# A change to a kernel

A Trainium2 kernel in Tile for eight cores. Each change is traced through the code before it is run; then its result is given, and at the end why.

## The inputs

From the reference program:

~~~python
D_MODEL = 1024
BATCH = 1
SEQ = 2048
DEPTH = 1
SSM_WIDTH = 512
SSM_GROUP = 16
SSM_GROUPS = SSM_WIDTH // SSM_GROUP
SSM_STATE = 64
ATT_HEADS = 8
ATT_HEAD_DIM = 64
ATT_WIDTH = ATT_HEADS * ATT_HEAD_DIM
KV_LATENT = 128
IDX_HEADS = 4
IDX_HEAD_DIM = 64
TOPK_MAX = 256
Q_BLOCK = 128
FFN_HIDDEN = ((-(-8 * D_MODEL // 3) + 255) // 256) * 256
IN_SIZES = (SSM_WIDTH, ATT_WIDTH, KV_LATENT, IDX_HEADS * IDX_HEAD_DIM, IDX_HEAD_DIM, IDX_HEADS, D_MODEL, D_MODEL)
D_IN = sum(IN_SIZES)
EPS = 1e-6
kernel_name = "hybrid_s5_dsa_swiglu_adaln"
~~~

The reference program's inputs, by name, type and shape, before any split over the cores:

~~~text
x: bfloat16 [1, 2048, 1024]
c: bfloat16 [1, 1024]
w_mod: bfloat16 [1, 1024, 6144]
b_mod: bfloat16 [1, 6144]
norm1_g: bfloat16 [1, 1024]
w_in: bfloat16 [1, 1024, 3524]
ssm_a_re: bfloat16 [1, 32, 64]
ssm_a_im: bfloat16 [1, 32, 64]
ssm_log_dt: bfloat16 [1, 32]
ssm_b_re: bfloat16 [1, 32, 64, 16]
ssm_b_im: bfloat16 [1, 32, 64, 16]
ssm_c_re: bfloat16 [1, 32, 16, 64]
ssm_c_im: bfloat16 [1, 32, 16, 64]
ssm_d: bfloat16 [1, 512]
w_ssm_glu: bfloat16 [1, 512, 2048]
b_ssm_glu: bfloat16 [1, 2048]
kv_norm_g: bfloat16 [1, 128]
idx_k_norm_g: bfloat16 [1, 64]
w_uk: bfloat16 [1, 128, 8, 64]
w_uv: bfloat16 [1, 128, 8, 64]
w_attn_proj: bfloat16 [1, 512, 1024]
w_out: bfloat16 [1, 1024, 1024]
norm2_g: bfloat16 [1, 1024]
w_ffn_gate: bfloat16 [1, 1024, 2816]
w_ffn_up: bfloat16 [1, 1024, 2816]
w_ffn_down: bfloat16 [1, 2816, 1024]
final_g: bfloat16 [1024]
~~~

## The kernel

This version passes the check below. Parts that the changes do not touch are left out, as marked.

~~~python
import math
import numpy as np
import concourse.bass as bass
from concourse import mybir
from concourse.replica_groups import PhysicalAddress, get_dma_mask_from_physical, logical_to_physical_core_id
F32 = mybir.dt.float32
BF16 = mybir.dt.bfloat16
F16 = mybir.dt.float16
ACT = mybir.ActivationFunctionType
OP = mybir.AluOpType
AX = mybir.AxisListType
CORES = ("core_a", "core_b", "hbm")
GROUPS = [list(range(8))]
EPS = 1e-6
NEG = -1.0e30
MAGIC = 12582912.0
TWO_PI = 2.0 * math.pi
D, HID, TOPK = 1024, 2816, 256
C_XS, C_Q, C_IX, C_GA = 0, 512, 1024, 1476
N_IX = 452
SPAN = 2.0 ** 13
DELTA = SPAN * 2.0 ** -31
QS = 256.0
NEG_S = -3.0 * SPAN
NIT = 16
NST = 8
NITA = 15
RING = 6
NPRE = 4
def input_shard_spec():
    return {
        "w_mod": (None, None, CORES),
        "b_mod": (None, CORES),
    }
def kernel(tc, ins, outs):
    nc = tc.nc
    out = outs[0]
    vec, act, pool, pe, sp = nc.vector, nc.scalar, nc.gpsimd, nc.tensor, nc.sync
    import contextlib
    st = contextlib.ExitStack()
    with st:
        cst = st.enter_context(tc.sbuf_pool(name="cst", bufs=1))
        sml = st.enter_context(tc.sbuf_pool(name="sml", bufs=2))
        wk = st.enter_context(tc.sbuf_pool(name="wk", bufs=2))
        big = st.enter_context(tc.sbuf_pool(name="big", bufs=1))
        ring = st.enter_context(tc.sbuf_pool(name="ring", bufs=1))
        phase = contextlib.ExitStack()
        st.enter_context(phase)
        def newpool(name):
            phase.close()
            return phase.enter_context(tc.sbuf_pool(name=name, bufs=1, reuse_waits="tile"))
# ... lines 52 to 54 left out
        def T(shape, dt, name, p=cst, **kw):
            return p.tile(list(shape), dt, name=name, **kw)
        def mmps(name="mm"):
            return ps.tile([128, 512], F32, name=name, tag="mm")
        def allgather(dst, src, stream=None):
            with tc.collective(replica_groups=GROUPS, shared_outs=[dst], sems=1, stream=stream) as cc:
                (r,) = cc.sems
                n = len(src.shape) - 1
                f = " ".join("abcd"[:n])
                inc = cc.remote_dma_broadcast_einops(dst, src, remote_sem=r, repeat=f"R p {f} -> S p R {f}")
                cc.wait_inc(r, inc, acquire=[dst])
        def alltoall(dst, src, stream=None):
            with tc.collective(replica_groups=GROUPS, shared_outs=[dst], sems=1, stream=stream) as cc:
                (r,) = cc.sems
                inc = cc.remote_dma_broadcast_einops(
                    dst, src, remote_sem=r, rearrange="R (S c) f -> S (R c) f", sizes={"S": 8, "R": 8})
                cc.wait_inc(r, inc, acquire=[dst])
        ET = mybir.EngineType
# ... lines 73 to 87 left out
        def wview(name, c0=None, c1=None):
            v = ins[name][0]
            if c0 is not None:
                v = v[:, c0:c1]
            return v.rearrange("(k p) n -> p k n", p=128)
# ... lines 93 to 95 left out
        pool.memset(idf[:], 0.0)
        pool.affine_select(out=idf[:], in_=idf[:], compare_op=OP.not_equal, fill=1.0, base=0,
                           pattern=[[-1, 128]], channel_multiplier=1)
        mhalf = T([128, 8], F32, "mhalf")
# ... lines 100 to 109 left out
        def bcast(ap_1d, n, name):
            t = T([128, n], BF16, name)
            pool.dma_start(t[:], ap_1d.unsqueeze(0).broadcast_to([128, n]))
            return t
# ... lines 114 to 123 left out
        def rsqrt_pool(dst, src, w):
            pool.tensor_tensor(out=dst, in0=src, in1=mhalf[:, 0:w], op=OP.pow)
        tp = ps.tile([128, 512], BF16, name="tp", tag="mm")
# ... lines 127 to 130 left out
        vec.tensor_copy(cond2[:, :, 0], condf[:])
        vec.tensor_tensor(out=cond2[:, :, 1], in0=condf[:], in1=cond2[:, :, 0], op=OP.subtract)
        accA = T([128, 8, 128], F32, "accA", big)
        accB = T([128, 8, 256], F32, "accB", big, tag="accB")
# ... lines 135 to 140 left out
            vec.tensor_scalar(dst[:], ddB[:, :, 0:n], off, -DELTA, op0=OP.add, op1=OP.mult)
            vec.tensor_tensor(out=acc[:], in0=acc[:], in1=dst[:], op=OP.add)
        actc = T([128, 3], F32, "actc")
        vec.memset(actc[:, 2:3], -MAGIC)
        vec.memset(actc[:, 0:1], 0.25)
        vec.memset(actc[:, 1:2], MAGIC)
        cuts = (2.0 * TOPK - 1024 - 1.5, TOPK - 0.5)
        edges = (-7.5 * DELTA, 2048.5 * DELTA)
        nedge = T([128, 2], F32, "nedge")
        ncut = T([128, 1], F32, "ncut")
        cut4, edge4 = T([128, 4], F32, "cut4"), T([128, 4], F32, "edge4")
        for e in range(2):
            vec.memset(edge4[:, 2 * e:2 * e + 2], edges[e])
            for t in range(2):
                vec.memset(cut4[:, 2 * e + t:2 * e + t + 1], cuts[t])
        vec.memset(ncut[:], -cuts[0])
        for e in range(2):
            vec.memset(nedge[:, e:e + 1], -edges[e])
        pms = []
        for kh in range(2):
            pm = pl.tile([128, 1024], F32, name="pm", tag="pb")
            for i in range(6):
                for k in range(4 * kh, 4 * kh + 4):
                    pe.matmul(pm[:, 2 * i:2 * i + 2], lhsT=wmod[:, k, 128 * i:128 * i + 128], rhs=cond2[:, k, :],
                              start=(k % 4 == 0), stop=(k % 4 == 3))
            pms.append(pm[:, 0:12].rearrange("p (i t) -> p i t", t=2))
        tp2 = ps.tile([128, 512], BF16, name="tp2", tag="mm")
# ... lines 168 to 174 left out
        vec.tensor_tensor(out=m6[:, 1], in0=m6[:, 0], in1=pms[1], op=OP.add)
        vec.tensor_tensor(out=mod6[:], in0=m6[:, 1, :, 0], in1=pvec[:, 24:30], op=OP.add)
        vec.tensor_tensor(out=mod6[:], in0=mod6[:], in1=m6[:, 1, :, 1], op=OP.add)
# ... lines 178 to 189 left out
        def wtile(name, shape, view, after=None):
            t = T(shape, BF16, name, ring, tag="w", bufs=RING)
            if after is not None:
                vec.tensor_copy(t[:, 0, 0:1], after)
            sp.dma_start(t[:], view)
            return t
        pidg = pool.partition_id()
        def mine(name, pat):
            v = ins[name][0].rearrange("(g s) " + pat + " -> s g " + pat, s=8)
            return v[bass.ds(pidg, 1)].rearrange("o g " + pat + " -> (o g) " + pat)
# ... lines 200 to 222 left out
        vec.scalar_tensor_tensor(out=a1[:], in0=scale1, scalar=1.0, in1=pvec[:, 8:16], op0=OP.add, op1=OP.mult)
        gkm = T([128, 1], F32, "gkm")
        vec.tensor_reduce(out=gkm[:], in_=gk[:], axis=AX.X, op=OP.max, apply_absolute_value=True)
        uh = T([128, 8, 256], BF16, "uh", big)
        ul = T([128, 8, 256], BF16, "ul", er)
        pts_ = [pl.tile([128, 1024], F32, name="pix", tag="pb") for _ in range(2)]
        trs = {}
        def xtrans(k):
            tx = mmps("tx")
            for k2 in range(2):
                for t in range(2):
                    pe.transpose(tx[:, 256 * k2 + 128 * t:256 * k2 + 128 * t + 128], xn[:, t, 128 * (k + k2):128 * (k + k2) + 128], idf[:])
                trs[k + k2] = tx[:, 256 * k2:256 * k2 + 256]
        def proj(k):
            for t in range(2):
                for i, u in enumerate((uh, ul)):
                    pe.matmul(pts_[t][:, 0:N_IX], lhsT=u[:, k, 128 * t:128 * t + 128], rhs=wix[:, k, :],
                              start=(k == 0 and i == 0), stop=(k == 7 and i == 1))
# ... lines 241 to 257 left out
        svt = ps.tile([128, 512], BF16, name="svt", tag="mm")
# ... lines 259 to 261 left out
        def xs_proj(gp, g2):
            if g2 == 0:
                pxs.append(mmps("px"))
            g = 2 * gp + g2
            for k in range(8):
                pe.matmul(pxs[gp][:, 256 * g2:256 * g2 + 256], lhsT=wxs[:, k, 128 * g:128 * g + 128], rhs=uh[:, k, :], start=(k == 0), stop=(k == 7))
        def xs_copy(gp):
            act.copy(xst[:, 2 * gp:2 * gp + 2, :].rearrange("p a b -> p (a b)"), pxs[gp][:])
# ... lines 270 to 286 left out
        def inv_norm(t):
            vec.tensor_scalar(s8[:, t], s8[:, t], 1e-30, None, op0=OP.add)
            rsqrt_pool(r8[:, t], s8[:, t], 4)
        kth = ps.tile([128, 1024], F16, name="kth", tag="mm")
# ... lines 291 to 299 left out
        KT = T([128, 8, 256], F16, "KT", big, tag="KT")
# ... lines 301 to 304 left out
        cth = ps.tile([128, 1024], F16, name="cth", tag="mm")
# ... lines 306 to 319 left out
        def q_ops(t):
# ... lines 321 to 325 left out
            def tr(src, dst):
                th = ps.tile([128, 512], F16, name="thq", tag="mm")
                for h in range(4):
                    pe.transpose(th[:, 128 * h:128 * h + 128], src[:, h].rearrange("p a b -> p (a b)"), idh[:])
                return lambda: act.copy(dst[:, :, 128 * t:128 * t + 128], th[:].rearrange("p (h q) -> p h q", h=4))
# ... lines 331 to 347 left out
        vec.tensor_tensor(out=wa[:], in0=s8[:], in1=r8[:], op=OP.mult)
# ... lines 349 to 353 left out
        vec.tensor_reduce(out=wsum[:], in_=wa[:], axis=AX.X, op=OP.add, apply_absolute_value=True)
# ... lines 355 to 365 left out
        vec.scalar_tensor_tensor(out=a2[:], in0=scale2, scalar=1.0, in1=pvec[:, 16:24], op0=OP.add, op1=OP.mult)
# ... lines 367 to 376 left out
        def low_edge():
            vec.tensor_scalar(wn[:], wrow[:], 0.0, None, op0=OP.min)
            vec.tensor_reduce(out=lo[:], in_=wn[:], axis=AX.X, op=OP.add)
            vec.tensor_scalar(lo[:], lo[:], gkm[:, 0:1], 8.02 * QS, op0=OP.mult, op1=OP.mult)
            vec.tensor_scalar(L0[:], lo[:], -(2.0 ** -10) * SPAN, None, op0=OP.add)
            vec.tensor_scalar(H0[:], lo[:], (1.0 - 2.0 ** -10) * SPAN, None, op0=OP.add)
        md = newpool("md")
        def pt_(name, shape=(128, 4)):
            return T(list(shape), F32, name, md)
        def ptt(o, a, b, op):
            pool.tensor_tensor(out=o, in0=a, in1=b, op=op)
        def pts(o, a, s1, s2, o1, o2=None):
            if o2 is None:
                pool.tensor_scalar(o, a, s1, None, op0=o1)
            else:
                pool.tensor_scalar(o, a, s1, s2, op0=o1, op1=o2)
        are, aim = svec[:, 0:4], svec[:, 4:8]
# ... lines 394 to 413 left out
        NP = 9
# ... lines 415 to 419 left out
        def outer(o, v, w):
            ptt(o, v.unsqueeze(1).broadcast_to([128, 4, NP]), w.unsqueeze(2).broadcast_to([128, 4, NP]), OP.mult)
# ... lines 422 to 443 left out
        tiles = ((accA, 128, 1024), (accB, 256, 2048))
# ... lines 445 to 460 left out
        def tables():
            act.activation(mg[:], mg[:], ACT.Exp)
            act.activation(trg[:].rearrange("p a g n -> p (a g n)"), angf, ACT.Sin, scale=TWO_PI)
            act.activation(lb[:], lba[:], ACT.Sin, scale=TWO_PI)
# ... lines 465 to 467 left out
        def ctab(i):
            tcp = ps.tile([128, 512], BF16, name="tcp", tag="mm")
            pe.transpose(tcp[:, 0:64], crow[:, i].rearrange("p a b -> p (a b)"), idb[0:64, 0:64])
            act.copy(crt[:, i].rearrange("p g c -> p (g c)"), tcp[:, 0:64])
            act.mul(crn[:, i].rearrange("p g c -> p (g c)"), tcp[:, 0:64], -1.0)
# ... lines 473 to 492 left out
        jkA = T([128, 1024], BF16, "jkA", md, tag="rl", bufs=3)
        def tiny(name, w=1):
            return T([128, w], F32, name, sml, tag=name, bufs=2)
        def countA(neg_thr, c):
            act.activation(jkA[:], accs[0], ACT.Sign, bias=neg_thr, accum_out=c)
        cs2 = T([128, 2, 2], F32, "cs2", sml)
# ... lines 499 to 526 left out
        ptt(tq[:], lm1[:], aim, OP.mult)
        ptt(cim[:], cim[:], tq[:], OP.subtract)
        ptt(cim[:], cim[:], den[:], OP.mult)
        def bc16(a):
            return a.unsqueeze(2).broadcast_to([128, 4, 16])
# ... lines 532 to 535 left out
        ptt(tb[:], bi[:], bc16(cim[:]), OP.mult)
        ptt(bbr[:], bbr[:], tb[:], OP.subtract)
        ptt(bbi[:], bi[:], bc16(cre[:]), OP.mult)
        ptt(tb[:], br[:], bc16(cim[:]), OP.mult)
        ptt(bbi[:], bbi[:], tb[:], OP.add)
        WET = T([128, 4, 8, 16], BF16, "WET", md)
        WSWT = T([128, 4, 8, 16], BF16, "WSWT", md)
        WY = T([128, 4, 9, 16], BF16, "WY", md)
        WY2 = T([128, 4, 9, 16], BF16, "WY2", md)
        def pair(dst, n, terms, op):
            os_ = []
            for q, (kd, coef) in enumerate(terms):
                o = T([128, 4, 9, 16], F32, f"pr{q}", md, tag=f"pr{q}")
                ptt(o[:, :, 0:n, :], coef.unsqueeze(2).broadcast_to([128, 4, n, 16]),
                    trg[:, kd, :, 0:n].unsqueeze(3).broadcast_to([128, 4, n, 16]), OP.mult)
                os_.append(o[:, :, 0:n, :])
            ptt(dst[:], os_[0], os_[1], op)
        pair(WET, 8, ((0, bbr[:]), (1, bbi[:])), OP.subtract)
        X = T([128, 4, 256], BF16, "X", big, tag="X")
        alltoall(X[:].rearrange("p g j -> p (g j)"), xst[:].rearrange("p g j -> p (g j)"))
        pair(WSWT, 8, ((1, bbr[:]), (0, bbi[:])), OP.add)
        for hf in (0, 1):
            ptt(lng[:, hf], lng[:, hf], lnrs[hf][:], OP.subtract)
        pair(WY, 9, ((2, crt[:, 0]), (3, crt[:, 1])), OP.subtract)
        def f_cst():
            act.activation(cst_t[:], lng[:], ACT.Sin, scale=TWO_PI)
        CTt, STt = cst_t[:, 0], cst_t[:, 1]
        wide = T([128, 2048], F32, "wide", md)
        w16 = wide[:].bitcast(F16)
        y16, j16 = w16[:, 0:2048], w16[:, 2048:4096]
        def countB(thr, c):
            vec.tensor_scalar(j16, y16, thr, None, op0=OP.is_ge, op1=OP.add, accum_out=c)
        wukT = T([128, 4, 128], BF16, "wukT", md, tag="dgd")
        qT = T([128, 4, 256], F16, "qT", md, tag="zc")
        qlat = T([128, 8, 256], F16, "qlat", big)
        qlv = qlat[:].rearrange("p (a b) j -> p a b j", b=2)
        def f_wuk():
            tw = ps.tile([128, 512], BF16, name="tw", tag="mm")
            for hp in range(4):
                pe.transpose(tw[:, 128 * hp:128 * hp + 128], wuk[:, 128 * hp:128 * hp + 128], idb[:])
            act.copy(wukT[:].rearrange("p a b -> p (a b)"), tw[:])
        def f_q(gp):
            pq = mmps("pq")
            for g2 in range(2):
                hp = 2 * gp + g2
                for k in range(8):
                    pe.matmul(pq[:, 256 * g2:256 * g2 + 256], lhsT=wq[:, k, 128 * hp:128 * hp + 128], rhs=uh[:, k, :],
                              start=(k == 0), stop=(k == 7))
            act.copy(qT[:, 2 * gp:2 * gp + 2, :].rearrange("p a b -> p (a b)"), pq[:])
        def f_ql(h2, hh):
            pa = mmps("pqa")
            for i in range(2):
                hp = 2 * hh + i
                pe.matmul(pa[:, 256 * i:256 * i + 256], lhsT=wukT[64 * h2:64 * h2 + 64, hp, :],
                          rhs=qT[64 * h2:64 * h2 + 64, hp, :], start=True, stop=True)
            act.mul(qlv[:, 2 * hh:2 * hh + 2, h2, :], pa[:].rearrange("p (a j) -> p a j", a=2), 0.125)
        sga = T([128, 8, 256], BF16, "sga", big, tag="qhl")
        sgb = T([128, 8, 256], BF16, "sgb", big)
        def f_gate(i, fp):
            dst = (sga, sgb)[i // 2]
            pg = mmps("pg")
            for f2 in range(2):
                for k in range(8):
                    c0 = 128 * (2 * fp + f2)
                    pe.matmul(pg[:, 256 * f2:256 * f2 + 256], lhsT=wg[i][:, k, c0:c0 + 128], rhs=uh[:, k, :],
                              start=(k == 0), stop=(k == 7))
            f0 = 4 * (i % 2) + 2 * fp
            act.activation(dst[:, f0:f0 + 2, :].rearrange("p a b -> p (a b)"), pg[:], ACT.Sigmoid)
        gbc = T([128, 3, D], BF16, "gbc", big)
        mrow = T([24, 128], BF16, "mrow")
        def f_row():
            tpm = ps.tile([128, 512], BF16, name="tpm", tag="mm")
            pe.transpose(tpm[0:24, 0:128], m24[:], idb[:])
            act.copy(mrow[:], tpm[0:24, 0:128])
            scr = nc.dram_tensor("gate_rows", [3, D], BF16).ap()
            sp.dma_start(scr.rearrange("i (k p) -> (i k) p", p=128), mrow[:])
            sp.dma_start(gbc[:], scr.unsqueeze(0).broadcast_to([128, 3, D]))
        wes = {}
        def f_we(src, nm):
            dst = T([128, 4, 128], BF16, nm, md, tag="wsw" if nm == "WSW" else nm)
            wes[nm] = dst
            tt_ = ps.tile([128, 512], BF16, name="tt_", tag="mm")
            for g in range(4):
                pe.transpose(tt_[:, 128 * g:128 * g + 128], src[:, g].rearrange("p l c -> p (l c)"), idb[:])
            act.copy(dst[:].rearrange("p g m -> p (g m)"), tt_[:])
        ss = {}
        WT = T([128, 4, 128], BF16, "WT", md)
        def f_toep():
            fpad = T([128, 4, 240], BF16, "fpad", md)
            ypad = T([128, 4, 256], BF16, "ypad", md)
            ss["pads"] = (fpad, ypad)
            pair(WY2, 9, ((3, crn[:, 0]), (2, crn[:, 1])), OP.add)
            pool.memset(fpad[:], 0.0)
            pool.memset(ypad[:], 0.0)
            ss["dgd"] = dgd = T([128, 4, 128], BF16, "dgd", md, tag="dgd")
            for g in range(4):
                pts(dgd[:, g, :], idf[:], svec[:, 8 + g:9 + g], None, OP.mult)
            pool.tensor_copy(fpad[:, :, 112:128], WET[:, :, 7, :])
            pool.tensor_copy(ypad[:, :, 128:256], WY[:, :, 0:8, :].rearrange("p g l c -> p g (l c)"))
        def f_ptz():
            (fpad, ypad), dgd = ss["pads"], ss["dgd"]
            ptz = pl.tile([128, 1024], F32, name="ptz", tag="pb")
            for g in range(4):
                for l in range(8):
                    pe.matmul(ptz[:, 128 * g:128 * g + 128], lhsT=fpad[:, g, 112 - 16 * l:240 - 16 * l],
                              rhs=ypad[:, g, 128 - 16 * l:256 - 16 * l], start=(l == 0), stop=False)
                pe.matmul(ptz[:, 128 * g:128 * g + 128], lhsT=idb[:], rhs=dgd[:, g, :], start=False, stop=True)
            act.copy(WT[:].rearrange("p g m -> p (g m)"), ptz[:, 0:512])
        def f_ep(gp):
            if gp == 0:
                ss["Ep"] = T([128, 4, 256], F32, "Ep", md, tag="Ep")
                ss["Zs"] = T([128, 4, 256], F32, "Zs", md, tag="lnr")
                pool.memset(ss["Zs"][:, :, 0:1], 0.0)
            pe1, pe2 = mmps("pe1"), mmps("pe2")
            for g2 in range(2):
                g = 2 * gp + g2
                pe.matmul(pe1[:, 256 * g2:256 * g2 + 256], lhsT=wes["WE"][:, g, :], rhs=X[:, g, :], start=True, stop=True)
                pe.matmul(pe2[:, 256 * g2:256 * g2 + 256], lhsT=wes["WSW"][:, g, :], rhs=X[:, g, :], start=True, stop=True)
            sl = slice(2 * gp, 2 * gp + 2)
            t1 = T([128, 512], F32, "t1", md, tag="rl", bufs=3)
            ev = ss["Ep"][:, sl].rearrange("p a b -> p (a b)")
            vec.tensor_tensor(out=ev, in0=pe1[:], in1=CTt[:, sl].rearrange("p a b -> p (a b)"), op=OP.mult)
            vec.tensor_tensor(out=t1[:], in0=pe2[:], in1=STt[:, sl].rearrange("p a b -> p (a b)"), op=OP.mult)
            ptt(ev, ev, t1[:], OP.add)
        def f_zs(gp):
            Ep, Zs = ss["Ep"], ss["Zs"]
            for g in (2 * gp, 2 * gp + 1):
                vec.tensor_tensor_scan(out=Zs[:, g, 1:256], data0=m8[:, g:g + 1].broadcast_to([128, 255]), data1=Ep[:, g, 0:255],
                                       initial=0.0, op0=OP.mult, op1=OP.add)
            if gp == 0:
                ss["zc"] = T([128, 4, 256], BF16, "zc", md, tag="zc")
                ss["zsn"] = T([128, 4, 256], BF16, "zsn", md, tag="zsn")
                pool.memset(ss["zc"][:, :, 0:1], 0.0)
                pool.memset(ss["zsn"][:, :, 0:1], 0.0)
# ... lines 670 to 672 left out
        gy = T([128, 4, 256], BF16, "gy", big, tag="xst")
        def f_y(gp):
            py = mmps("py")
            for g2 in range(2):
                g = 2 * gp + g2
                o = py[:, 256 * g2:256 * g2 + 256]
                pe.matmul(o, lhsT=WT[:, g, :], rhs=X[:, g, :], start=True, stop=False)
                pe.matmul(o, lhsT=WY[:, g, 1:9, :].rearrange("p l c -> p (l c)"), rhs=ss["zc"][:, g, :], start=False, stop=False)
                pe.matmul(o, lhsT=WY2[:, g, 1:9, :].rearrange("p l c -> p (l c)"), rhs=ss["zsn"][:, g, :], start=False, stop=True)
            act.activation(gy[:, 2 * gp:2 * gp + 2, :].rearrange("p a b -> p (a b)"), py[:], ACT.Gelu_apprx_tanh)
        from functools import partial as P_
        fill = {0: [f_row, f_wuk, P_(f_q, 0)], 1: [P_(f_q, 1)], 2: [P_(f_we, WET, "WE"), P_(f_ql, 0, 0)],
                3: [P_(f_we, WSWT, "WSW"), P_(f_ql, 0, 1)], 4: [f_cst], 5: [P_(f_ql, 1, 0)], 6: [P_(f_ql, 1, 1), f_toep],
                7: [P_(f_ep, 0)], 8: [P_(f_ep, 1), P_(f_gate, 0, 0)], 9: [P_(f_gate, 0, 1)], 10: [P_(f_zs, 0), P_(f_gate, 1, 0)],
                11: [P_(f_zs, 1), P_(f_gate, 1, 1)], 12: [P_(f_gate, 2, 0), P_(f_gate, 2, 1)],
                13: [f_ptz, P_(f_gate, 3, 0)], 14: [P_(f_gate, 3, 1), P_(f_y, 0)], 15: [P_(f_y, 1)]}
        nw = T([128, NIT + 1], F32, "nw", sml, bufs=1)
        ttA = tiny("ttA")
        vec.tensor_copy(y16, accs[1])
        for e in range(2):
            countB(edges[e], cs2[:, e, 1:2])
        ge, mlo, mhi = (tiny(nm, 4) for nm in ("ge", "mlo", "mhi"))
        lo2, hi2, wd2 = (tiny(nm, 2) for nm in ("lo2", "hi2", "wd2"))
        csf = cs2[:].rearrange("p e t -> p (e t)")
        vec.tensor_tensor(out=ge[:], in0=csf, in1=cut4[:], op=OP.is_ge)
        vec.tensor_scalar(mlo[:], ge[:], -1.0, -NEG, op0=OP.add, op1=OP.mult)
        vec.tensor_scalar(mhi[:], ge[:], -NEG, None, op0=OP.mult)
        vec.tensor_tensor(out=mlo[:], in0=mlo[:], in1=edge4[:], op=OP.add)
        vec.tensor_tensor(out=mhi[:], in0=mhi[:], in1=edge4[:], op=OP.add)
        vec.tensor_tensor(out=lo2[:], in0=mlo[:, 0:2], in1=mlo[:, 2:4], op=OP.max)
        vec.tensor_tensor(out=hi2[:], in0=mhi[:, 0:2], in1=mhi[:, 2:4], op=OP.min)
        vec.tensor_tensor(out=lo2[:], in0=lo2[:], in1=L0[:], op=OP.max)
        vec.tensor_tensor(out=hi2[:], in0=hi2[:], in1=H0[:], op=OP.min)
        vec.tensor_tensor(out=wd2[:], in0=hi2[:], in1=lo2[:], op=OP.subtract)
        wts = [T([128, NIT + 1], F32, f"wt{t}", sml, bufs=1) for t in range(2)]
        for t in (1, 0):
            vec.tensor_scalar(wts[t][:], pw2[:], wd2[:, t:t + 1], 0.5, op0=OP.mult, op1=OP.mult)
        wt1 = wts[1]
        tt1 = tiny("ttB")
        vec.tensor_tensor(out=tt1[:], in0=lo2[:, 1:2], in1=wt1[:, 0:1], op=OP.add)
        vec.tensor_scalar(nw[:], wts[0][:], -1.0, None, op0=OP.mult)
        vec.tensor_scalar(ttA[:], lo2[:, 0:1], -1.0, nw[:, 0:1], op0=OP.mult, op1=OP.add)
        loB = None
        state = [[ttA, wts[0], None], [tt1[:], wt1]]
        itA = [0]
        def stepA():
            i = itA[0]
            itA[0] += 1
            nt = state[0][0]
            c = tiny("cA")
            countA(nt[:, 0:1], c[:])
            sg_ = tiny("sgA")
            act.activation(sg_[:], c[:], ACT.Sign, bias=ncut[:, 0:1])
            state[0][2] = sg_
            if i + 1 < NITA:
                n2 = tiny("ntA")
                act.activation(n2[:], sg_[:], ACT.Identity, scale=nw[:, i + 1:i + 2], bias=nt[:, 0:1])
                state[0][0] = n2
        for i in range(NIT):
            tt, wt = state[1]
            ib = i % NST
            ix = ib if ib == NST - 1 else ib + 1
            c = tiny("cB")
            countB(tt, c[:])
            dl = tiny("dlB")
            vec.tensor_scalar(dl[:], c[:], cuts[1], wt[:, ib:ib + 1], op0=OP.is_ge, op1=OP.mult)
            tn = tiny("ttB")
            vec.scalar_tensor_tensor(out=tn[:], in0=dl[:], scalar=wt[:, ix:ix + 1], in1=tt, op0=OP.subtract, op1=OP.add)
            state[1][0] = tn[:]
            if ib == NST - 1:
                th_ = tiny("thB")
                vec.tensor_scalar(th_[:], tn[:], wt[:, ib:ib + 1], None, op0=OP.add)
                if loB is None:
                    ta = tiny("taB")
                    vec.scalar_tensor_tensor(out=ta[:], in0=tn[:], scalar=-1.0, in1=th_[:], op0=OP.mult, op1=OP.max)
                    th_ = ta
                fz = tiny("fzB")
                vec.tensor_scalar(fz[:], th_[:], 2.0 ** -10, 2.0 ** -23, op0=OP.mult, op1=OP.add)
                l2 = tiny("l2B")
                if loB is None:
                    vec.tensor_tensor(out=l2[:], in0=tn[:], in1=fz[:], op=OP.subtract)
                else:
                    vec.scalar_tensor_tensor(out=l2[:], in0=tn[:], scalar=fz[:, 0:1], in1=loB, op0=OP.subtract, op1=OP.add)
                w2 = tiny("w2B")
                vec.scalar_tensor_tensor(out=w2[:], in0=fz[:], scalar=2.0, in1=wt[:, ib:ib + 1], op0=OP.mult, op1=OP.add)
                if i + 1 < NIT:
                    wt = T([128, NIT + 1], F32, "wtB", sml, bufs=1)
                    vec.tensor_scalar(wt[:], pw2[:], w2[:, 0:1], 0.5, op0=OP.mult, op1=OP.mult)
                    loB = l2[:]
                    vec.tensor_scalar(y16, accs[1], loB, None, op0=OP.subtract)
                    state[1] = [wt[:, 0:1], wt]
                else:
                    state[1] = [l2, w2]
            if i < NITA - 2:
                stepA()
            for fn in fill.get(i, ()):
                fn()
        mbA = T([128, 1024], BF16, "mbA", big)
        mbB = T([128, 2048], BF16, "mbB", big)
        mbs = (mbA, mbB)
        def finish(t):
            tot = 1024 * (t + 1)
            if t == 0:
                sgh = tiny("sgh")
                vec.tensor_scalar(sgh[:], state[0][2][:], -1.0, 0.5, op0=OP.add, op1=OP.mult)
                loA = tiny("loA")
                vec.scalar_tensor_tensor(out=loA[:], in0=sgh[:], scalar=state[0][1][:, NITA - 1:NITA], in1=state[0][0][:],
                                         op0=OP.mult, op1=OP.subtract)
                state[0] = [loA, state[0][1][:, NITA - 1:NITA]]
            lo, wd_ = state[t]
            nhi = tiny(f"nhi{t}")
            vec.tensor_scalar(nhi[:], lo[:], -1.0, wd_[:, 0:1], op0=OP.mult, op1=OP.subtract)
            hi = tiny(f"hi{t}")
            vec.tensor_tensor(out=hi[:], in0=lo[:], in1=wd_[:, 0:1], op=OP.add)
            low = tiny(f"low{t}")
            vec.scalar_tensor_tensor(out=low[:], in0=wd_[:, 0:1], scalar=-0.5, in1=lo[:], op0=OP.mult, op1=OP.add)
            c = tiny(f"ch{t}", t + 1)
            def counts():
                jk = jkA if t == 1 else T([128, 1024], BF16, "jkC", at, tag="hn", bufs=2)
                for i in range(t + 1):
                    act.activation(jk[:], accs[t][:, 1024 * i:1024 * i + 1024], ACT.Sign, bias=nhi[:, 0:1], accum_out=c[:, i:i + 1])
            if t == 1:
                counts()
            eng = (pool, vec)[t]
            y = wide if t == 1 else T([128, 1024], F32, "yA", big, tag="KT")
            eng.tensor_scalar(y[:], accs[t], hi[:, 0:1], NEG, op0=OP.is_ge, op1=OP.mult)
            eng.tensor_tensor(out=y[:], in0=y[:], in1=accs[t], op=OP.add)
            yield
            if t == 0:
                counts()
                yield
            v9 = tiny(f"v9{t}", 9)
            vec.memset(v9[:, 8:9], NEG)
            vec.max(out=v9[:, 0:8], in_=y[:])
            yield
            rk = tiny(f"rk{t}")
            vec.tensor_scalar(rk[:], c[:, 0:1], -1.0, 2.0 * TOPK - 2.5 - tot, op0=OP.mult, op1=OP.add)
            if t == 1:
                vec.tensor_tensor(out=rk[:], in0=rk[:], in1=c[:, 1:2], op=OP.subtract)
            vec.tensor_scalar(rk[:], rk[:], 16.0, None, op0=OP.min)
            yield
            oh = tiny(f"oh{t}", 9)
            vec.tensor_scalar(oh[:], idx9[:], rk[:, 0:1], None, op0=OP.subtract)
            yield
            vec.tensor_tensor(out=oh[:], in0=oh[:], in1=oh[:], op=OP.mult)
            yield
            vec.scalar_tensor_tensor(out=oh[:], in0=oh[:], scalar=1.0, in1=v9[:], op0=OP.is_lt, op1=OP.mult)
            yield
            thr = tiny(f"thr{t}")
            vec.tensor_reduce(out=thr[:], in_=oh[:], axis=AX.X, op=OP.add)
            yield
            vec.tensor_tensor(out=thr[:], in0=thr[:], in1=low[:], op=OP.max)
            vec.tensor_scalar(mbs[t][:], accs[t], thr[:, 0:1], NEG, op0=OP.is_lt, op1=OP.mult)
        warm = tiny("warm")
        act.activation(warm[:], mhalf[:, 0:1], ACT.Exp)
        finB = finish(1)
        next(finB)
        wglu = [wtile(f"wglu{i}", [128, 2, 2048], wview("w_ssm_glu")[:, 2 * i:2 * i + 2, :]) for i in range(2)]
        wap = wtile("wap", [128, 4, 1024], wview("w_attn_proj"))
        wo = [wtile(f"wo{i}", [128, 4, 1024], wview("w_out")[:, 4 * i:4 * i + 4, :]) for i in range(2)]
        GY = T([128, 4, 256], BF16, "GY", big, tag="X")
        alltoall(GY[:].rearrange("p g j -> p (g j)"), gy[:].rearrange("p g j -> p (g j)"))
        yss = T([128, 8, 256], BF16, "yss", big)
        hb = T([128, 8], F32, "hb")
        pool.tensor_scalar(hb[:], pvec[:, 38:46], 0.5, None, op0=OP.mult)
        def glu(f):
            pv = mmps("pv")
            for half in range(2):
                for g in range(4):
                    c0 = 1024 * half + 128 * f
                    pe.matmul(pv[:, 256 * half:256 * half + 256], lhsT=wglu[g // 2][:, g % 2, c0:c0 + 128], rhs=GY[:, g, :],
                              start=(g == 0), stop=(g == 3))
            sg = T([128, 256], F32, "sg", wk, tag="w", bufs=11)
            act.activation(sg[:], pv[:, 256:512], ACT.Tanh, scale=0.5, bias=hb[:, f:f + 1])
            sv = T([128, 256], F32, "sv", wk, tag="w", bufs=11)
            act.activation(sv[:], pv[:, 0:256], ACT.Identity, bias=pvec[:, 30 + f:31 + f])
            svs[f] = (sg, sv)
        svs = {}
        def glu_gate(f):
            sg, sv = svs.pop(f)
            pool.tensor_scalar(sg[:], sg[:], 0.5, 0.5, op0=OP.mult, op1=OP.add)
            pool.tensor_tensor(out=sv[:], in0=sg[:], in1=sv[:], op=OP.mult)
            pool.tensor_tensor(out=yss[:, f, :], in0=sv[:], in1=sga[:, f, :], op=OP.mult)
        def logits_half(n, hf):
            t, h = heads[n]
            w = (128, 256)[t]
            rsl = 512 // w
            pb = pl.tile([128, 1024], F32, name="pb", tag="pb")
            for q2 in range(2):
                r0 = (hf * 2 + q2) * rsl
                pe.matmul(pb[:, 512 * q2:512 * q2 + 512], lhsT=qlat[:, h, 128 * t:128 * t + 128],
                          rhs=cT[:, r0:r0 + rsl, 0:w], start=True, stop=True)
            hs[n].setdefault("pb", []).append(pb)
        heads = [(t, h) for t in (1, 0) for h in range(8)]
        hs = [{} for _ in heads]
        logits_half(0, 0)
        logits_half(0, 1)
        stepA()
        stepA()
        while itA[0] < NITA:
            stepA()
        for f in range(4):
            glu(f)
            glu_gate(f)
        for _ in finB:
            pass
        finA = finish(0)
        next(finA)
        for f in range(4, 8):
            glu(f)
        at = newpool("at")
        attT = T([128, 4, 256], BF16, "attT", big)
        pairs, oTs = {}, {}
        def a_mask(n):
            t, h = heads[n]
            ng = T([128, 2048], F32, "ng", at, tag="ng", bufs=2)
            m0 = -NEG
            for hf, pb in enumerate(hs[n]["pb"]):
                m1 = T([128, 1], F32, "m1", sml, tag="m1", bufs=6)
                vec.tensor_tensor_reduce(out=ng[:, 1024 * hf:1024 * hf + 1024], in0=pb[:], in1=mbs[t][:, 1024 * hf:1024 * hf + 1024],
                                         scale=-1.0, scalar=m0, op0=OP.add, op1=OP.min, accum_out=m1[:])
                m0 = m1[:, 0:1]
            hs[n].update(ng=ng, m=m0)
        def a_exp(n):
            t, h = heads[n]
            tot = 1024 * (t + 1)
            if n % 2 == 0:
                pairs[n // 2] = dict(Z=T([128, 2], F32, "Z", sml, tag="Z", bufs=3), PT=T([128, 16, 2, 128], F16, "PT", at, tag="PT", bufs=2))
            P = T([128, 2048], F16, "P", at, tag="P", bufs=2)
            act.activation(P[:, 0:tot], hs[n]["ng"][:, 0:tot], ACT.Exp, scale=-1.0, bias=hs[n]["m"],
                           accum_out=pairs[n // 2]["Z"][:, n % 2:n % 2 + 1])
            hs[n]["P"] = P
        def a_trans(n):
            t, h = heads[n]
            hs[n]["tr"] = []
            for k8 in range(t + 1):
                tr = ps.tile([128, 8, 128], F16, name="tr", tag="mm")
                for j in range(8):
                    pe.transpose(tr[:, j, :], hs[n]["P"][:, 1024 * k8 + 128 * j:1024 * k8 + 128 * j + 128], idh[:])
                hs[n]["tr"].append(tr)
        def a_evict(n):
            t, h = heads[n]
            for k8, tr in enumerate(hs[n]["tr"]):
                o = pairs[n // 2]["PT"][:, 8 * k8:8 * k8 + 8, n % 2, :]
                if (k8 if t == 1 else n % 2) == 0:
                    vec.tensor_copy(o, tr[:])
                else:
                    act.copy(o, tr[:])
        def a_sums(p):
            z = pairs[p]
            vec.reciprocal(z["Z"][:], z["Z"][:])
            dgz = T([128, 2, 128], F16, "dgz", sml)
            for i in range(2):
                pool.tensor_scalar(dgz[:, i, :], idh[:], z["Z"][:, i:i + 1], None, op0=OP.mult)
            z["dgz"] = dgz
        def a_bcast(p):
            z = pairs[p]
            z["pz"] = pz = mmps("pz")
            pe.matmul(pz[:, 0:256], lhsT=ones_h[:], rhs=z["dgz"][:].rearrange("p h q -> p (h q)"), start=True, stop=True)
            z["zb"] = T([128, 256], F32, "zb", at, tag="zb", bufs=2)
        def a_zcopy(p):
            z = pairs[p]
            act.copy(z["zb"][:], z["pz"][:, 0:256])
        def a_values(p):
            t = heads[2 * p][0]
            z = pairs[p]
            nkt = 8 * (t + 1)
            z["po"] = po = mmps("po")
            for kt in range(nkt):
                cw = cN[:, kt, 0, :] if t == 0 else cN[:, kt // 2, kt % 2, :]
                pe.matmul(po[:, 0:256], lhsT=cw, rhs=z["PT"][:, kt].rearrange("p h q -> p (h q)"), start=(kt == 0), stop=(kt == nkt - 1))
        def a_scale(p):
            t = heads[2 * p][0]
            z = pairs[p]
            if t not in oTs:
                oTs[t] = T([128, 8, 128], F16, "oT", at, tag="oT", bufs=2)
            zb = z["zb"]
            h0 = heads[2 * p][1]
            vec.tensor_tensor(out=oTs[t][:, h0:h0 + 2, :].rearrange("p h q -> p (h q)"), in0=z["po"][:, 0:256], in1=zb[:], op=OP.mult)
        def a_out(t):
            pu = mmps("pu")
            for h in range(8):
                pe.matmul(pu[64 * (h % 2):64 * (h % 2) + 64, 128 * (h // 2):128 * (h // 2) + 128],
                          lhsT=wuv[:, 64 * h:64 * h + 64], rhs=oTs[t][:, h, :], start=True, stop=True)
            act.copy(attT[:, :, 128 * t:128 * t + 128], pu[:].rearrange("p (a q) -> p a q", a=4))
# ... lines 958 to 960 left out
        def u2(k, c0, c1):
            return u2s[k // 4][:, k % 4, c0:c1]
        ms = {}
        def f32tmp():
            return T([128, 1024], F32, "tg", at, tag="tg")
        def m_pp(t):
            ms["pp"] = pp = pl.tile([128, 1024], F32, name="pp", tag="pb")
            for f in range(8):
                for k in range(4):
                    pe.matmul(pp[:, 128 * f:128 * f + 128], lhsT=wap[:, k, 128 * f:128 * f + 128], rhs=attT[:, k, 128 * t:128 * t + 128],
                              start=(k == 0), stop=(k == 3))
        def m_mix(t, parts, eng):
            tmp = f32tmp()
            n = 8 // parts
            for i in range(parts):
                fs = slice(n * i, n * i + n)
                ts_ = slice(128 * t, 128 * t + 128)
                v = tmp[:].rearrange("p (f q) -> p f q", f=8)[:, fs]
                vec.tensor_tensor(out=v, in0=ms["pp"][:].rearrange("p (f q) -> p f q", f=8)[:, fs], in1=sgb[:, fs, ts_], op=OP.mult)
                eng.tensor_tensor(out=mg_[:, fs, ts_], in0=v, in1=yss[:, fs, ts_], op=OP.add)
        def m_wo(t, c0, c1):
            pw = ms[f"pw{c0}"] = pl.tile([128, 1024], F32, name="pw", tag="pb")
            for k in range(8):
                pe.matmul(pw[:, 0:c1 - c0], lhsT=mg_[:, k, 128 * t:128 * t + 128],
                          rhs=wo[k // 4][:, k % 4, c0:c1], start=(k == 0), stop=(k == 7))
        def m_res(t, c0, c1):
            if c0 == 0:
                ms["tg"] = f32tmp()
                ms["v"] = T([128, 2], F32, "r2v", sml, tag=f"r2v{t}")
            cs = slice(c0, c1)
            vec.tensor_tensor(out=ms["tg"][:, cs], in0=ms[f"pw{c0}"][:, 0:c1 - c0], in1=gbc[:, 0, cs], op=OP.mult)
            vec.tensor_tensor(out=h[:, t, cs], in0=ms["tg"][:, cs], in1=x_sb[:, t, cs], op=OP.add)
        def m_sq(t, q, c0, c1):
            sqh = T([128, 768], BF16, "sqh", at, tag="sqh")
            act.activation(sqh[:, 0:c1 - c0], h[:, t, c0:c1], ACT.Square, scale=D ** -0.5, accum_out=ms["v"][:, q:q + 1])
        def m_norm(t):
            v = ms["v"]
            vec.tensor_scalar(v[:, 0:1], v[:, 0:1], v[:, 1:2], EPS, op0=OP.add, op1=OP.add)
            r = T([128, 1], F32, "r2", sml, tag=f"r2r{t}")
            rsqrt_pool(r[:], v[:, 0:1], 1)
            hn = T([128, D], BF16, "hn", at, tag="hn", bufs=2)
            vec.tensor_scalar(hn[:], h[:, t, :], r[:, 0:1], None, op0=OP.mult)
            ms["hn"] = hn
        def m_u2t(t):
            ms["tu"] = []
            for a in range(2):
                tu = ps.tile([128, 512], BF16, name="tu", tag="mm")
                for k in range(4):
                    pe.transpose(tu[:, 128 * k:128 * k + 128], ms["hn"][:, 512 * a + 128 * k:512 * a + 128 * k + 128], idb[:])
                ms["tu"].append(tu)
        def m_u2e(t):
            for k in range(8):
                o, i_ = u2(k, 128 * t, 128 * t + 128), ms["tu"][k // 4][:, 128 * (k % 4):128 * (k % 4) + 128]
                if k >= 4:
                    act.activation(o, i_, ACT.Identity, scale=a2[:, k:k + 1], bias=shift2[:, k:k + 1])
                else:
                    vec.tensor_scalar(o, i_, a2[:, k:k + 1], shift2[:, k:k + 1], op0=OP.mult, op1=OP.add)
        def gup(ch):
            w = T([128, 2, 8, 256], BF16, "wgu", ring, tag="w", bufs=RING)
            sp.dma_start(w[:, 0], wgv[:, :, 256 * ch:256 * ch + 256])
            sp.dma_start(w[:, 1], wuv_[:, :, 256 * ch:256 * ch + 256])
            return w
        wgu = []
        def pe_late(s):
            if s == 12:
                m_pp(1)
            elif s in (15, 17):
                m_wo(1, 256 * (s - 15), 256 * (s - 15) + 512)
        def dve_late(s):
            if s == 13:
                m_mix(1, 1, pool)
            elif s in (16, 17):
                m_res(1, 512 * (s - 16), 512 * (s - 16) + 512)
            elif s == 18:
                m_norm(1)
        def act_late(s):
            if s in (16, 17):
                m_sq(1, s - 16, 512 * (s - 16), 512 * (s - 16) + 512)
        for s in range(20):
            p = s // 2 - 2 if s % 2 == 0 and 4 <= s < 20 else None
            if s == 12:
                a_out(1)
# ... lines 1043 to 1046 left out
            if s == 1:
                next(finA)
            if 2 <= s <= 17:
                a_trans(s - 2)
            if p is not None:
                a_bcast(p)
            if s + 1 < 16:
                logits_half(s + 1, 0)
            if p is not None:
                a_values(p)
            if s + 1 < 8:
                logits_half(s + 1, 1)
            pe_late(s)
            if p is not None:
                a_zcopy(p)
            if s % 2 == 1 and 5 <= s:
                a_scale((s - 5) // 2)
            if s % 2 == 1 and 3 <= s <= 17:
                a_sums((s - 3) // 2)
            if 3 <= s <= 6:
                glu_gate(s + 1)
            if 4 <= s <= 7:
                for _ in range((1, 2, 2, 2)[s - 4]):
                    next(finA, None)
            if 2 <= s <= 17:
                a_evict(s - 2)
# ... lines 1073 to 1077 left out
        def ffn1(i):
            pf = mmps("pf")
            for q in range(2):
                for k in range(8):
                    pe.matmul(pf[:, 128 * q:128 * q + 128], lhsT=wgu[i // 2][:, q, k, 128 * (i % 2):128 * (i % 2) + 128],
                              rhs=u2(k, 128, 256), start=(k == 0), stop=(k == 7))
            sl_ = T([128, 256], F32, "sl_", wk, tag="w", bufs=11)
            act.activation(sl_[:, 0:128], pf[:, 0:128], ACT.Silu)
            act.copy(sl_[:, 128:256], pf[:, 128:256])
            pool.tensor_tensor(out=hid1[:, i, :], in0=sl_[:, 0:128], in1=sl_[:, 128:256], op=OP.mult)
# ... lines 1088 to 1170 left out
        def phys(arm, r):
            return logical_to_physical_core_id(arm.logical - arm.logical % 8 + r, arm.node_id_4)
# ... lines 1173 to 1195 left out
~~~

## The check

Each version is built for the chip and then run in the instruction-level simulator with its race detector on. The run must end, and the outputs must be finite and agree with the reference within bounds. A version can fail by a data race, a semaphore race, a deadlock, NaN or inf, wrong values, a read of memory that it has not written, or a refusal by the build. The simulator fills memory that was never written with NaN and refuses most reads of bytes that still belong to an earlier tile. Tile gives a tile its slot at its first write; tiles of one tag take their slots in the order in which the code first writes them, while other ready work may be reordered; a deadlock over slots is found when the kernel is built.

## Change 1, to the kernel above

~~~diff
--- before.py
+++ after.py
@@ -27,6 +27,7 @@
 NITA = 15
 RING = 6
 NPRE = 4
+NO_A = (4, 5, 14)
 def input_shard_spec():
     return {
         "w_mod": (None, None, CORES),
@@ -147,13 +148,11 @@
         cuts = (2.0 * TOPK - 1024 - 1.5, TOPK - 0.5)
         edges = (-7.5 * DELTA, 2048.5 * DELTA)
         nedge = T([128, 2], F32, "nedge")
-        ncut = T([128, 1], F32, "ncut")
         cut4, edge4 = T([128, 4], F32, "cut4"), T([128, 4], F32, "edge4")
         for e in range(2):
             vec.memset(edge4[:, 2 * e:2 * e + 2], edges[e])
             for t in range(2):
                 vec.memset(cut4[:, 2 * e + t:2 * e + t + 1], cuts[t])
-        vec.memset(ncut[:], -cuts[0])
         for e in range(2):
             vec.memset(nedge[:, e:e + 1], -edges[e])
         pms = []
@@ -565,7 +564,7 @@
         y16, j16 = w16[:, 0:2048], w16[:, 2048:4096]
         def countB(thr, c):
             vec.tensor_scalar(j16, y16, thr, None, op0=OP.is_ge, op1=OP.add, accum_out=c)
-        wukT = T([128, 4, 128], BF16, "wukT", md, tag="dgd")
+        wukT = T([128, 4, 128], BF16, "wukT", md)
         qT = T([128, 4, 256], F16, "qT", md, tag="zc")
         qlat = T([128, 8, 256], F16, "qlat", big)
         qlv = qlat[:].rearrange("p (a b) j -> p a b j", b=2)
@@ -681,12 +680,11 @@
                 pe.matmul(o, lhsT=WY2[:, g, 1:9, :].rearrange("p l c -> p (l c)"), rhs=ss["zsn"][:, g, :], start=False, stop=True)
             act.activation(gy[:, 2 * gp:2 * gp + 2, :].rearrange("p a b -> p (a b)"), py[:], ACT.Gelu_apprx_tanh)
         from functools import partial as P_
-        fill = {0: [f_row, f_wuk, P_(f_q, 0)], 1: [P_(f_q, 1)], 2: [P_(f_we, WET, "WE"), P_(f_ql, 0, 0)],
-                3: [P_(f_we, WSWT, "WSW"), P_(f_ql, 0, 1)], 4: [f_cst], 5: [P_(f_ql, 1, 0)], 6: [P_(f_ql, 1, 1), f_toep],
-                7: [P_(f_ep, 0)], 8: [P_(f_ep, 1), P_(f_gate, 0, 0)], 9: [P_(f_gate, 0, 1)], 10: [P_(f_zs, 0), P_(f_gate, 1, 0)],
-                11: [P_(f_zs, 1), P_(f_gate, 1, 1)], 12: [P_(f_gate, 2, 0), P_(f_gate, 2, 1)],
-                13: [f_ptz, P_(f_gate, 3, 0)], 14: [P_(f_gate, 3, 1), P_(f_y, 0)], 15: [P_(f_y, 1)]}
-        nw = T([128, NIT + 1], F32, "nw", sml, bufs=1)
+        fill = {0: [f_row, f_wuk], 1: [P_(f_we, WET, "WE")], 2: [P_(f_we, WSWT, "WSW")], 3: [P_(f_q, 0)], 4: [f_cst, P_(f_q, 1)],
+                5: [P_(f_ql, 0, 0), P_(f_ql, 0, 1), P_(f_ql, 1, 0)], 6: [P_(f_ql, 1, 1), f_toep], 7: [P_(f_ep, 0), P_(f_gate, 0, 0)],
+                8: [P_(f_ep, 1), P_(f_gate, 0, 1), P_(f_gate, 1, 0)], 9: [P_(f_gate, 1, 1)], 10: [P_(f_zs, 0), P_(f_gate, 2, 0), P_(f_gate, 2, 1)],
+                11: [P_(f_zs, 1), P_(f_gate, 3, 0)], 12: [P_(f_gate, 3, 1)],
+                13: [f_ptz], 14: [P_(f_y, 0)], 15: [P_(f_y, 1)]}
         ttA = tiny("ttA")
         vec.tensor_copy(y16, accs[1])
         for e in range(2):
@@ -710,35 +708,43 @@
         wt1 = wts[1]
         tt1 = tiny("ttB")
         vec.tensor_tensor(out=tt1[:], in0=lo2[:, 1:2], in1=wt1[:, 0:1], op=OP.add)
-        vec.tensor_scalar(nw[:], wts[0][:], -1.0, None, op0=OP.mult)
-        vec.tensor_scalar(ttA[:], lo2[:, 0:1], -1.0, nw[:, 0:1], op0=OP.mult, op1=OP.add)
+        vec.tensor_scalar(ttA[:], lo2[:, 0:1], -1.0, wts[0][:, 0:1], op0=OP.mult, op1=OP.subtract)
         loB = None
         state = [[ttA, wts[0], None], [tt1[:], wt1]]
         itA = [0]
-        def stepA():
-            i = itA[0]
+        def stepA_count():
+            state[0][2] = tiny("cA")
+            countA(state[0][0][:, 0:1], state[0][2][:])
+        def stepA_less():
+            wt = state[0][1]
+            dl = tiny("dlA")
+            vec.tensor_scalar(dl[:], state[0][2][:], cuts[0], wt[:, itA[0]:itA[0] + 1], op0=OP.is_lt, op1=OP.mult)
+            state[0][2] = dl
             itA[0] += 1
-            nt = state[0][0]
-            c = tiny("cA")
-            countA(nt[:, 0:1], c[:])
-            sg_ = tiny("sgA")
-            act.activation(sg_[:], c[:], ACT.Sign, bias=ncut[:, 0:1])
-            state[0][2] = sg_
-            if i + 1 < NITA:
-                n2 = tiny("ntA")
-                act.activation(n2[:], sg_[:], ACT.Identity, scale=nw[:, i + 1:i + 2], bias=nt[:, 0:1])
-                state[0][0] = n2
+        def stepA_move():
+            if itA[0] < NITA:
+                nt = tiny("ntA")
+                vec.scalar_tensor_tensor(out=nt[:], in0=state[0][2][:], scalar=state[0][1][:, itA[0]:itA[0] + 1], in1=state[0][0][:],
+                                         op0=OP.subtract, op1=OP.add)
+                state[0][0] = nt
         for i in range(NIT):
             tt, wt = state[1]
             ib = i % NST
             ix = ib if ib == NST - 1 else ib + 1
             c = tiny("cB")
             countB(tt, c[:])
+            stepping = i not in NO_A and itA[0] < NITA
+            if stepping:
+                stepA_count()
             dl = tiny("dlB")
             vec.tensor_scalar(dl[:], c[:], cuts[1], wt[:, ib:ib + 1], op0=OP.is_ge, op1=OP.mult)
+            if stepping:
+                stepA_less()
             tn = tiny("ttB")
             vec.scalar_tensor_tensor(out=tn[:], in0=dl[:], scalar=wt[:, ix:ix + 1], in1=tt, op0=OP.subtract, op1=OP.add)
             state[1][0] = tn[:]
+            if stepping:
+                stepA_move()
             if ib == NST - 1:
                 th_ = tiny("thB")
                 vec.tensor_scalar(th_[:], tn[:], wt[:, ib:ib + 1], None, op0=OP.add)
@@ -763,8 +769,6 @@
                     state[1] = [wt[:, 0:1], wt]
                 else:
                     state[1] = [l2, w2]
-            if i < NITA - 2:
-                stepA()
             for fn in fill.get(i, ()):
                 fn()
         mbA = T([128, 1024], BF16, "mbA", big)
@@ -773,11 +777,8 @@
         def finish(t):
             tot = 1024 * (t + 1)
             if t == 0:
-                sgh = tiny("sgh")
-                vec.tensor_scalar(sgh[:], state[0][2][:], -1.0, 0.5, op0=OP.add, op1=OP.mult)
                 loA = tiny("loA")
-                vec.scalar_tensor_tensor(out=loA[:], in0=sgh[:], scalar=state[0][1][:, NITA - 1:NITA], in1=state[0][0][:],
-                                         op0=OP.mult, op1=OP.subtract)
+                vec.scalar_tensor_tensor(out=loA[:], in0=state[0][0][:], scalar=-1.0, in1=state[0][2][:], op0=OP.mult, op1=OP.subtract)
                 state[0] = [loA, state[0][1][:, NITA - 1:NITA]]
             lo, wd_ = state[t]
             nhi = tiny(f"nhi{t}")
@@ -796,6 +797,8 @@
             eng = (pool, vec)[t]
             y = wide if t == 1 else T([128, 1024], F32, "yA", big, tag="KT")
             eng.tensor_scalar(y[:], accs[t], hi[:, 0:1], NEG, op0=OP.is_ge, op1=OP.mult)
+            if t == 1:
+                yield
             eng.tensor_tensor(out=y[:], in0=y[:], in1=accs[t], op=OP.add)
             yield
             if t == 0:
@@ -823,10 +826,18 @@
             yield
             vec.tensor_tensor(out=thr[:], in0=thr[:], in1=low[:], op=OP.max)
             vec.tensor_scalar(mbs[t][:], accs[t], thr[:, 0:1], NEG, op0=OP.is_lt, op1=OP.mult)
+        stepA_count()
+        finB = finish(1)
+        next(finB)
         warm = tiny("warm")
         act.activation(warm[:], mhalf[:, 0:1], ACT.Exp)
-        finB = finish(1)
-        next(finB)
+        stepA_less()
+        stepA_move()
+        while itA[0] < NITA:
+            stepA_count()
+            next(finB)
+            stepA_less()
+            stepA_move()
         wglu = [wtile(f"wglu{i}", [128, 2, 2048], wview("w_ssm_glu")[:, 2 * i:2 * i + 2, :]) for i in range(2)]
         wap = wtile("wap", [128, 4, 1024], wview("w_attn_proj"))
         wo = [wtile(f"wo{i}", [128, 4, 1024], wview("w_out")[:, 4 * i:4 * i + 4, :]) for i in range(2)]
@@ -867,10 +878,6 @@
         hs = [{} for _ in heads]
         logits_half(0, 0)
         logits_half(0, 1)
-        stepA()
-        stepA()
-        while itA[0] < NITA:
-            stepA()
         for f in range(4):
             glu(f)
             glu_gate(f)
@@ -878,7 +885,7 @@
             pass
         finA = finish(0)
         next(finA)
-        for f in range(4, 8):
+        for f in (4, 5):
             glu(f)
         at = newpool("at")
         attT = T([128, 4, 256], BF16, "attT", big)
@@ -1056,6 +1063,9 @@
                 a_values(p)
             if s + 1 < 8:
                 logits_half(s + 1, 1)
+            if s == 0:
+                glu(6)
+                glu(7)
             pe_late(s)
             if p is not None:
                 a_zcopy(p)
~~~

### Trace

1. Hunks in order.
 - `NO_A = (4, 5, 14)` is new.
 - `ncut` and its memset go.
 - `wukT` leaves tag "dgd" for its own tag in `md`, 1024 bytes per partition.
 - `fill` is rearranged and `nw` removed; `ttA` is computed from `wts[0]`.
 - `stepA` splits into `stepA_count` (ACT), `stepA_less` and `stepA_move` (VectorE), with tags "cA", "dlA", "ntA".
 - The loop calls them between the B operations; the old `stepA` calls go.
 - `finish(0)` builds `loA` without `sgh`; `finish(1)` gains a yield between its two `wide` operations.
 - The last A steps move ahead of the `wglu` loads; `glu(6)` and `glu(7)` move into `s == 0`.

2. Does A still take 15 steps? In the loop, i = 0..3 gives 4, i = 6..13 gives 8, i = 15 gives 1. So `itA[0]` is 13 at the exit. After it, `stepA_count()`, then `stepA_less` uses column 13 and sets 14; `stepA_move` sees 14 < 15 and uses column 14. The `while` runs once: count, `next(finB)`, less with column 14, `itA[0]` = 15, and `stepA_move` does nothing. That is 15 counts.

3. Does the arithmetic match? `state[0][0]` holds minus the threshold. Before, `n2` was `nt - wt[i+1]*sign(c - cut)`. Now `dl = (c < cuts[0]) * wt[i]`, then `nt = (dl - wt[i+1]) + nt`.
 - This agrees if `wt[i] = 2*wt[i+1]`: less gives `+wt[i+1]`, otherwise `-wt[i+1]`. The line filling `pw2` is left out, but the B recurrence subtracts `wt[:, ix]` from `dl` built from `wt[:, ib]` with the same `pw2`, which is a bisection only with halving columns.
 - First trip: i = 0 uses column 0 for less and column 1 for move, because `itA[0] += 1` stands between them. Middle: columns 7 and 8. Last: column 14, no move.
 - The cut is 512 - 1024 - 1.5 = -513.5. A sum of signs is a whole number, so the cut itself is never met and `Sign` against `is_lt` cannot differ.

4. Start and end values. `ttA = lo2*(-1) - wts[0][:, 0:1]` equals the old `-lo2 + nw[0]`. At the end the old `loA` was threshold when not less, and threshold minus `wt[14]` when less. The new one is `-nt - dl`, with `dl` either 0 or `wt[14]`: identical. `state[0][2]` at that point is `dl`, not the count, because the last `stepA_less` reassigned it. `wd_` still comes from column 14.

5. Are the removed names read elsewhere in print? `ncut` was read only by the removed `Sign`, and `nw` only by removed lines; `sgh` likewise. Lines 499 to 526 are left out and could name `ncut`, but nothing printed suggests it.

6. Operand legality. `tensor_scalar` in `stepA_less` takes an fp32 immediate and a [128, 1] fp32 pointer, all SBUF, from partition 0. `scalar_tensor_tensor` has two SBUF inputs both starting in quadrant 0, so the quadrant hazard in the Trainium skill's VectorE page does not apply. That page also warns that the DRAIN does not make a same-engine read-after-write safe: `dl` is read right after a neighbouring write. These are tiles, and the dependency tracking on tile accesses covers ACT to VectorE (`cA`) and VectorE to VectorE (`dlA`) with semaphores.

7. Slots of the tiny tags, two each. "cA": the count is read by one `stepA_less`, then free. "dlA": read by `stepA_move`; the last survives until `loA`, with no further "dlA" after it. "ntA": the new tile reads the old one, two live at most; the first old one is `ttA`, under another tag. On the skipped trips 4, 5 and 14 nothing is created. No cycle arises.

8. `finish(1)` with the extra yield. It reads `state[1]`, set to `[l2, w2]` at i = 15, so starting before A ends is sound. The first `next` does the counts into `jkA` and writes `wide`; the second does the add. Between them `stepA_less`, `stepA_move` and `countA` touch `jkA`, `accs[0]` and small tiles, not `wide`. `y16` lies inside `wide`, but its last `countB` precedes in code. Three writers of `jkA` are all ACT operations on a junk tile with tracked ordering. `for _ in finB` then finishes the rest.

9. The new `fill`, producer before consumer:
 - `wukT` at 0, `qT` halves at 3 and 4, `f_ql` at 5 (three) and 6. All four combinations appear: (0,0), (0,1), (1,0), (1,1).
 - `WE` at 1, `WSW` at 2, `f_cst` at 4, `f_ep` at 7 and 8.
 - `f_toep` at 6, `f_ptz` at 13, `f_y` at 14 and 15.
 - Gates: (0,0) at 7, (0,1) and (1,0) at 8, (1,1) at 9, (2,0) and (2,1) at 10, (3,0) at 11, (3,1) at 12. All eight.
 - `zc` shares its tag with `qT`: the last `qT` read is at 6, the first `zc` write in `f_zs(0)` at 10. `f_zs` is partly left out, but its first `zc` memset is printed.
 - `dgd` no longer shares with `wukT`, which only removes a wait. The growth in `md` is 1 KiB; its total cannot be formed.

10. Ring and weights. `f_q` now frees `wq` at trip 4 rather than 1. Could a gate weight wait for that slot in a cycle? `f_q` needs `wq`, `uh`, a PSUM tile and an ACT copy, none coming from a gate weight, and the gates begin at 7. The queue can be delayed but not closed into a ring.

11. `glu(6)` and `glu(7)` at `s == 0`. Their results are popped by `glu_gate(s + 1)` at s = 5 and 6; `svs` has them by then. In "w" of `wk`, 11 slots: glu 0 to 3 are gated at once, glu 4 to 7 hold 8 tiles. No printed tile of that tag comes between them. `wglu` is held slightly longer; a later `gup` DMA may wait for it, but `glu` waits on no such DMA. Each `pv` is freed by its two ACT reads. They stand behind `logits_half(1, ...)`, whose "pb" slots are released by the mask of head 0, which depends on `mbs[1]` and not on glu 6 or 7. The placement of `a_mask` and `a_exp` is left out.

12. PSUM. Each moved fill function writes a fresh "mm" tile that ACT or VectorE evacuates in the same function, two at a time at most in `f_ep`. Live tiles never share a bank, so no new collision pair appears.

13. Weighing. No fault was found. The riskiest new access is the `state[0][2]` read in `loA`, which must be the last `dl`; the reassignment `state[0][2] = dl` in `stepA_less`, after the count of step 15, closes it. What stays open is `md` space and unseen uses of `ncut`. The forecast is that the version passes.

Verdict before the run: it passes the check (chance of passing: 88 in 100).

### Result

The version passed the check.

## Why change 1 passed

A near version deadlocked:

~~~text
concourse.bass_interp.DeadlockException: Deadlock detected!
Tile dgd_1073 (needed by I-1074, InstTensorScalarPtr from kernel.py::389) is waiting for a slot of tag 'dgd' (without tag= or offset=, a tile's tag is its name) of pool 'md' (bufs=1); all of that tag's slots are held by wukT_858.
Tile wgu_2055 (needed by I-2056, InstDMACopy from kernel.py::1027) is waiting for a slot of tag 'w' of pool 'ring' (bufs=6); all of that tag's slots are held by wap_1445, wglu0_1441, wglu1_1443, wgu_2013, wo0_1447, wo1_1449.
If the tiles on a line above must be live at the same time, raise bufs= for their tag or give some of them another tag.
[cut]
~~~

From that version to this one:

~~~diff
--- before.py
+++ after.py
@@ -565,5 +565,5 @@
         def countB(thr, c):
             vec.tensor_scalar(j16, y16, thr, None, op0=OP.is_ge, op1=OP.add, accum_out=c)
-        wukT = T([128, 4, 128], BF16, "wukT", md, tag="dgd")
+        wukT = T([128, 4, 128], BF16, "wukT", md)
         qT = T([128, 4, 256], F16, "qT", md, tag="zc")
         qlat = T([128, 8, 256], F16, "qlat", big)
@@ -682,8 +682,8 @@
         from functools import partial as P_
         fill = {0: [f_row, f_wuk], 1: [P_(f_we, WET, "WE")], 2: [P_(f_we, WSWT, "WSW")], 3: [P_(f_q, 0)], 4: [f_cst, P_(f_q, 1)],
-                5: [P_(f_gate, 0, 0)], 6: [P_(f_gate, 0, 1), f_toep], 7: [P_(f_ep, 0), P_(f_gate, 1, 0), P_(f_gate, 1, 1)],
-                8: [P_(f_ep, 1), P_(f_gate, 2, 0)], 9: [P_(f_gate, 2, 1)], 10: [P_(f_zs, 0), P_(f_gate, 3, 0), P_(f_ql, 1, 0)],
-                11: [P_(f_zs, 1), P_(f_gate, 3, 1), P_(f_ql, 1, 1)], 12: [P_(f_ql, 0, 0)],
-                13: [f_ptz, P_(f_ql, 0, 1)], 14: [P_(f_y, 0)], 15: [P_(f_y, 1)]}
+                5: [P_(f_ql, 0, 0), P_(f_ql, 0, 1), P_(f_ql, 1, 0)], 6: [P_(f_ql, 1, 1), f_toep], 7: [P_(f_ep, 0), P_(f_gate, 0, 0)],
+                8: [P_(f_ep, 1), P_(f_gate, 0, 1), P_(f_gate, 1, 0)], 9: [P_(f_gate, 1, 1)], 10: [P_(f_zs, 0), P_(f_gate, 2, 0), P_(f_gate, 2, 1)],
+                11: [P_(f_zs, 1), P_(f_gate, 3, 0)], 12: [P_(f_gate, 3, 1)],
+                13: [f_ptz], 14: [P_(f_y, 0)], 15: [P_(f_y, 1)]}
         ttA = tiny("ttA")
         vec.tensor_copy(y16, accs[1])
~~~

The place that could most easily have broken is where `wukT`'s last reads fall relative to `dgd`'s first write. Every `f_ql` reads `wukT`. In this version all four run by trip 6, the last in `6: [P_(f_ql, 1, 1), f_toep]`, ahead of the `f_toep` that writes `dgd`. `wukT` also no longer carries `tag="dgd"`.

In the near version it did, `f_toep` stood at trip 6, and the `f_ql` calls at trips 10, 11, 12 and 13. `dgd` needed the slot that `wukT` still held, and all four readers of `wukT` stand later in the code, which fits the message's first line: `dgd_1073` waiting on `wukT_858`, `bufs=1`.

The closing edge is not named. It may be `13: [f_ptz, P_(f_ql, 0, 1)]`: `f_ptz` reads `dgd` and stands ahead of the last `f_ql`, but ready work may be reordered and no line shown settles it. The `wgu_2055` line is likely downstream, since `wglu0`, `wglu1`, `wo0` and `wo1` are read only after `WT`, `gy` and `GY`, and `wap` only together with `attT`, which depends on the `qlat` that `f_ql` writes.

Tag "zc" was inverted there too: `f_zs(0)` at 10 writes `zc` while `qT` is read until 13. Now those reads end at 6. The printed lines do not mention it.

The earlier kernel kept `tag="dgd"`, protected by `f_ql(1, 1)` before `f_toep` in trip 6. Either edit alone: not run. The rule, from code and message: a one-slot tag's holder must reach its last read without needing the waiting tile.

On a chip. No chip run of this version is shown, and a pass in the simulator leaves that open.

The trace in hindsight. Step 9 decided it: it placed the four `f_ql` at trips 5 and 6, `f_toep` at 6 and the first `zc` write at 10, and saw that dropping the shared tag "only removes a wait". It did not name the inversion that the near version shows. The recounts hold: 13 + 1 + 1 = 15 counts, cut -513.5, eight gates, four `f_ql`, 8 live "w" tiles of 11, and 4·128·2 = 1024 bytes for `wukT`. Step 3 rested on the unseen `pw2` line, step 5 on unseen uses of `ncut`, step 9 on `md`'s unknown total and part of `f_zs`, step 11 on the unseen place of `a_mask`. The pass settles, for build and simulator, `md` space and a dangling `ncut`.

To carry over. When a schedule table is rearranged, for each pair of tiles sharing a one-slot tag check that every reader of the first is issued before the second's first write, and before anything that reads the second.
